# A change to a kernel

A Trainium2 kernel in Tile for eight cores. Each change is traced through the code before it is run; then its result is given, and at the end why.

## The inputs

From the reference program:

~~~python
D_MODEL = 1024
BATCH = 1
SEQ = 128
DEPTH = 2
DEC_BATCH = 1
DEC_SEQ = 512
PAST_LEN = 128
GRID_W = 64
HEAD_DIM = 64
N_HEADS = 8
N_KV_HEADS = 2
ATTN_WIDTH = N_HEADS * HEAD_DIM
KV_WIDTH = N_KV_HEADS * HEAD_DIM
POOL_WIDTH = D_MODEL - ATTN_WIDTH
POOL_WINDOWS = (2, 4, 8, 16)
N_POOL_GROUPS = 4
POOL_GROUP_DIM = POOL_WIDTH // N_POOL_GROUPS
IN_WIDTH = ATTN_WIDTH + 2 * KV_WIDTH + POOL_WIDTH
D_FF = 2816
CONV_WIDTH = 3
Q_BLOCK = 128
ROPE_THETA = 10000.0
EPS = 1e-6
N_MOD = 6
kernel_name = 'hybrid_attn_pool_diffusion_trunk'
_drawn_inputs = setup_float32
def setup_float32(seed: int = 0) -> dict:
    key = jax.random.key(0)
    ks = jax.random.split(key, 24)
    nrm = jax.random.normal
    f32 = jnp.float32
    d = D_MODEL
    return {
        'x_prompt': nrm(ks[0], (BATCH, SEQ, d), f32),
        'x_sample': nrm(ks[1], (DEC_BATCH, DEC_SEQ, d), f32),
        'cache_k': nrm(ks[2], (DEC_BATCH, DEPTH, PAST_LEN, N_KV_HEADS, HEAD_DIM), f32),
        'cache_v': nrm(ks[3], (DEC_BATCH, DEPTH, PAST_LEN, N_KV_HEADS, HEAD_DIM), f32),
        'c': nrm(ks[4], (DEC_BATCH, d), f32),
        'c_ctx': nrm(ks[5], (d,), f32),
        'w_mod': nrm(ks[6], (DEPTH, d, N_MOD * d), f32) * (0.5 * d ** -0.5),
        'b_mod': nrm(ks[7], (DEPTH, N_MOD * d), f32) * 0.01,
        'norm1_g': 1.0 + 0.05 * nrm(ks[8], (DEPTH, d), f32),
        'w_in': nrm(ks[9], (DEPTH, d, IN_WIDTH), f32) * d ** -0.5,
        'q_norm_g': 1.0 + 0.05 * nrm(ks[10], (DEPTH, HEAD_DIM), f32),
        'k_norm_g': 1.0 + 0.05 * nrm(ks[11], (DEPTH, HEAD_DIM), f32),
        'w_pool': nrm(ks[12], (DEPTH, N_POOL_GROUPS, POOL_GROUP_DIM, POOL_GROUP_DIM), f32) * POOL_GROUP_DIM ** -0.5,
        'pool_scale': 1.0 + 0.05 * nrm(ks[13], (DEPTH, POOL_WIDTH), f32),
        'w_out': nrm(ks[14], (DEPTH, d, d), f32) * d ** -0.5,
        'norm2_g': 1.0 + 0.05 * nrm(ks[15], (DEPTH, d), f32),
        'w_up': nrm(ks[16], (DEPTH, d, 2 * D_FF), f32) * d ** -0.5,
        'conv_w': nrm(ks[17], (DEPTH, CONV_WIDTH, 2 * D_FF), f32) * CONV_WIDTH ** -0.5,
        'conv_b': nrm(ks[18], (DEPTH, 2 * D_FF), f32) * 0.01,
        'w_down': nrm(ks[19], (DEPTH, D_FF, d), f32) * D_FF ** -0.5,
        'final_norm_g': 1.0 + 0.05 * nrm(ks[20], (d,), f32),
    }
def setup_float32(seed=0):
    import zlib
    import numpy as np
    out = dict(_drawn_inputs(seed))
    spreads = {}
    factors = {'cache_k': 8.0,
     'cache_v': 6.665,
     'b_mod': 3.696,
     'q_norm_g': 8.0,
     'pool_scale': 3.926,
     'conv_b': 8.0}
    for name, (base, spread) in spreads.items():
        noise = np.random.default_rng([zlib.crc32(name.encode()), seed]).standard_normal(out[name].shape)
        drawn = base * np.exp(spread * noise) if base else spread * noise
        out[name] = __import__('jax').numpy.asarray(drawn.astype(out[name].dtype))
    for name, factor in factors.items():
        out[name] = (out[name] * factor).astype(out[name].dtype)
    return out
def setup_inputs():
    return {k: jnp.asarray(v).astype(jnp.bfloat16) for k, v in setup_float32(0).items()}
~~~

## The kernel

This version passes the check below.

~~~python
import numpy as np
from concourse import mybir
import concourse.bass as bass
BF = mybir.dt.bfloat16
F32 = mybir.dt.float32
HF = mybir.dt.float16
F32R = mybir.dt.float32r
AF = mybir.ActivationFunctionType
OP = mybir.AluOpType
AX = mybir.AxisListType
PSUM = bass.MemoryType.PSUM
EPS = 1e-6
NT = 640
CH = [(0, 256, 0), (256, 256, 0), (512, 128, 1)]
GROUPS = [list(range(8))]
MW = [128, 128, 96]
def input_shard_spec():
    eight = ("core_a", "core_b", "hbm")
    return {
        "x_sample": (None, None, eight),
        "x_prompt": (None, None, eight),
        "c": (None, eight),
        "c_ctx": (eight,),
        "w_mod": (None, eight, None),
        "norm1_g": (None, eight),
        "norm2_g": (None, eight),
        "final_norm_g": (eight,),
        "w_out": (None, None, eight),
        "w_down": (None, eight, None),
        "cache_k": (None, None, None, "core_a", None),
        "cache_v": (None, None, None, "core_a", None),
    }
def _tables():
    import ml_dtypes
    bf = ml_dtypes.bfloat16
    ident = np.eye(128, dtype=np.float32)
    blk = np.zeros((128, 128), np.float32)
    blk[:64, :64] = 1.0 / 64
    blk[64:, 64:] = 1.0 / 64
    perm = np.zeros((128, 128), np.float32)
    for m in range(128):
        if (m % 32) < 16:
            perm[m + 16, m] = -1.0
        else:
            perm[m - 16, m] = 1.0
    t = np.arange(512)
    inv = (10000.0 ** (-np.arange(16, dtype=np.float32) / 16)).astype(np.float32)
    pos = np.stack([(t // 64), (t % 64)]).astype(np.float32)
    ang = np.zeros((128, 512), np.float32)
    for p in range(128):
        d = p % 64
        ang[p] = pos[d // 32] * inv[d % 16]
    cos, sin = np.cos(ang), np.sin(ang)
    pb = np.zeros((4, 128, 6, 128), np.float32)
    def band(w, L):
        m = np.zeros((L, L), np.float32)
        for q in range(L):
            lo, hi = max(q - w // 2, 0), min(q + (w - w // 2), L)
            m[lo:hi, q] = 1.0 / (hi - lo)
            m[q, q] -= 1.0
        return m
    for gi, w in enumerate((2, 4, 8, 16)):
        m = band(w, 512)
        pb[gi, :, 0] = m[0:128, 0:128]
        pb[gi, :, 1] = m[128:256, 128:256]
        pb[gi, :, 2] = m[384:512, 384:512]
        pb[gi, :, 3] = m[0:128, 128:256]
        pb[gi, :, 4] = m[256:384, 128:256]
        pb[gi, :, 5] = band(w, 128)
    small = np.concatenate([ident, blk, perm], axis=1)
    trig = np.concatenate([cos, sin], axis=1)
    return small.astype(bf), trig.astype(np.float16), pb.reshape(512, 768).astype(np.float16)
class _InOrder:
    def __init__(self, tc, engine):
        self._tc, self._engine = tc, engine
    def __getattr__(self, name):
        call = getattr(self._engine, name)
        def run(*args, **kw):
            return self._tc.keep_in_program_order(call(*args, **kw))
        return run
def kernel(tc, ins, outs):
    nc = tc.nc
    V, S, T = (_InOrder(tc, e) for e in (nc.vector, nc.scalar, nc.tensor))
    G, SP = _InOrder(tc, nc.gpsimd), nc.sync
    small_np, trig_np, pool_np = _tables()
    d_small = nc.inline_tensor(small_np, name="tab_small")
    d_trig = nc.inline_tensor(trig_np, name="tab_trig")
    d_pool = nc.inline_tensor(pool_np, name="tab_pool")
    pid = SP.partition_id()
    kvh = pid // 4
    pgrp = pid // 2
    import contextlib
    es = contextlib.ExitStack()
    with es:
        cp = es.enter_context(tc.tile_pool(name="const", bufs=1))
        wp = es.enter_context(tc.tile_pool(name="work", bufs=2))
        pm = es.enter_context(tc.tile_pool(name="pm", bufs=4, space=PSUM))
        ps2 = es.enter_context(tc.tile_pool(name="ps2", bufs=2, space=PSUM))
        def ct(shape, dt, name, tag=None):
            return cp.tile(shape, dt, name=name, tag=tag or name)
        def table(name):
            S.preload_act_table_set(name)
        def tab(inst):
            return inst
        def scoped(label):
            def deco(fn):
                def run(*a):
                    tag = "_".join(str(v) for v in a if isinstance(v, int))
                    with nc.named_scope(f"{label}_{tag}"):
                        return fn(*a)
                return run
            return deco
        chain = {"after": None, "prev": [], "depth": 2}
        sync = mybir.DependencyInfo(mybir.DependencyClass.Sync, mybir.DependencyReason.DATA)
        def load(out, in_):
            d = SP.dma_start(out=out, in_=in_)
            if chain["after"] is not None:
                tc.add_manual_dep(d.ins, chain["after"].ins.name, sync, reason="later load")
                depth = chain["depth"]
                if len(chain["prev"]) >= depth:
                    tc.add_manual_dep(d.ins, chain["prev"][-depth].ins.name, sync, reason="few loads in flight")
                chain["prev"].append(d)
        crow = ct([2, 128], BF, "crow")
        SP.dma_start(out=crow[0:1, :], in_=ins["c"][:, :])
        SP.dma_start(out=crow[1:2, :], in_=ins["c_ctx"].rearrange("(o f) -> o f", o=1))
        tbl = ct([128, 384], BF, "tbl")
        SP.dma_start(out=tbl[:], in_=d_small[:, :])
        ident, blk, perm = tbl[:, 0:128], tbl[:, 128:256], tbl[:, 256:384]
        xown = ct([128, 5, 128], BF, "xown")
        SP.dma_start(out=xown[:, 0:4, :], in_=ins["x_sample"][0].rearrange("(j p) f -> p j f", p=128))
        SP.dma_start(out=xown[:, 4, :], in_=ins["x_prompt"][0])
        wmod = [ct([128, 6144], BF, "wmod0", "wmod"), None]
        def load_wmod(l, j0, j1):
            load(out=wmod[l][:, j0 * 1024:j1 * 1024], in_=ins["w_mod"][l][:, j0 * 1024:j1 * 1024])
        load_wmod(0, 0, 1)
        load_wmod(0, 1, 2)
        ov = ct([19, 128], BF, "ov")
        G.dma_start(out=ov[12:14, :], in_=ins["norm1_g"][:, :])
        SP.dma_start(out=ov[0:12, :], in_=ins["b_mod"].rearrange("l (j f) -> (l j) f", f=1024)[:, bass.ds(pid * 128, 128)])
        G.dma_start(out=ov[14:16, :], in_=ins["norm2_g"][:, :])
        G.dma_start(out=ov[16:17, :], in_=ins["final_norm_g"].rearrange("(o f) -> o f", o=1))
        G.dma_start(out=ov[17:19, 0:64], in_=ins["q_norm_g"][:, :])
        G.dma_start(out=ov[17:19, 64:128], in_=ins["k_norm_g"][:, :])
        win = [ct([128, 8, 512], BF, "win0")]
        wup = [ct([128, 8, 704], BF, "wup0")]
        wdn = [ct([128, 3, 1024], BF, "wdn0")]
        weff = [ct([128, 8, 128], HF, f"weff{l}") for l in range(2)]
        wo2 = [ct([128, 4, 128], BF, "wo20", "wo2")]
        wo1 = [ct([128, 8, 128], BF, "wo10", "wo1")]
        wpl = [ct([128, 4, 128], BF, "wpl0", "wpl")]
        crk_t = ct([128, 2, 64], BF, "crk")
        vuc_t = ct([128, 2, 128], BF, "vuc")
        kgb_t = ct([128, 2, 64], BF, "kgb")
        crk = [crk_t[:, l, :] for l in range(2)]
        vuc = [vuc_t[:, l, :] for l in range(2)]
        kgb = [kgb_t[:, l, :] for l in range(2)]
        cv = ct([8, 704], BF, "cv")
        psr = ct([8, 128], BF, "psr")
        def load_qk(l):
            w = ins["w_in"][l].rearrange("(k p) f -> p k f", p=128)
            load(out=win[l][:, :, 0:64], in_=w[:, :, bass.ds(pid * 64, 64)])
            load(out=win[l][:, :, 64:128], in_=w[:, :, bass.ds(kvh * 64 + 512, 64)])
        def load_vu(l):
            w = ins["w_in"][l].rearrange("(k p) f -> p k f", p=128)
            load(out=win[l][:, :, 128:192], in_=w[:, :, bass.ds(kvh * 64 + 640, 64)])
            load(out=win[l][:, :, 192:256], in_=w[:, :, bass.ds(pid * 64 + 768, 64)])
        def load_kv_all(l):
            w = ins["w_in"][l].rearrange("(k p) f -> p k f", p=128)
            load(out=win[l][:, :, 256:512], in_=w[:, :, 512:768])
        def load_out(l):
            w = ins["w_out"][l]
            load(out=wo1[l][64:128, :, :], in_=w[0:512, :].rearrange("(r c) n -> c r n", c=64))
            load(out=wo2[l][:], in_=w[512:1024, :].rearrange("(g d) n -> d g n", d=128))
            load(out=wpl[l][:], in_=ins["w_pool"][l].rearrange("g c d -> c g d"))
        def load_up(l):
            w = ins["w_up"][l].rearrange("(k p) f -> p k f", p=128)
            for h in range(2):
                for k in (0, 4):
                    load(out=wup[l][:, k:k + 4, h * 352:h * 352 + 352], in_=w[:, k:k + 4, bass.ds(pid * 352 + h * 2816, 352)])
        def load_down(l):
            load(out=wdn[l][:, 0:2, :], in_=ins["w_down"][l, 0:256, :].rearrange("(k p) f -> p k f", p=128))
            load(out=wdn[l][0:96, 2, :], in_=ins["w_down"][l, 256:352, :])
        trig = ct([128, 1024], HF, "trig")
        ptab = ct([128, 6, 128], HF, "ptab")
        load_qk(0)
        for h in range(2):
            SP.dma_start(out=cv[0:6, h * 352:h * 352 + 352], in_=ins["conv_w"].rearrange("l c f -> (l c) f")[:, bass.ds(pid * 352 + h * 2816, 352)])
            SP.dma_start(out=cv[6:8, h * 352:h * 352 + 352], in_=ins["conv_b"][:, bass.ds(pid * 352 + h * 2816, 352)])
        def load_rest(l):
            load_kv_all(l)
        eps_t = ct([128, 1], F32, "eps_t")
        V.memset(eps_t[:], EPS)
        lnb = ct([128, 1], F32, "lnb")
        V.memset(lnb[:], 0.0)
        V.memset(lnb[0:64, :], float(np.log(0.125)))
        ones_c = ct([128, 1], BF, "ones_c")
        V.memset(ones_c[:], 1.0)
        ones8 = ct([8, 128], F32R, "ones8")
        V.memset(ones8[:].bitcast(F32), 1.0)
        X = ct([128, NT], F32, "X")
        kT = [ct([65, 640], HF, f"kT{l}") for l in range(2)]
        kTp = [ct([65, 128], HF, f"kTp{l}") for l in range(2)]
        qT = [ct([65, NT], HF, f"qT{l}") for l in range(2)]
        vu = [ct([128, 5, 192], HF, f"vu{l}") for l in range(2)]
        nmp = ct([128, 5, 65], HF, "nmp")
        Z = [ct([128, 514], HF, f"Z{m}") for m in range(6)]
        Zp = [ct([128, 130], HF, f"Zp{m}") for m in range(6)]
        def init_rest():
            V.memset(nmp[:], 0.0)
            for m in range(6):
                V.memset(Z[m][:, 0:514:513], 0.0)
                V.memset(Zp[m][:, 0:130:129], 0.0)
            for l in range(2):
                V.memset(kT[l][64:65, :], 1.0)
                V.memset(kTp[l][64:65, :], 1.0)
                V.memset(vu[l][:, :, 0:64], 1.0)
                V.memset(vuc_t[:, l, 0:64], 1.0)
        def per_chunk(fn):
            return [fn(ci, c) for ci, c in enumerate(CH)]
        mod_r = [ct([128, 8, 4], F32, "modr0"), ct([128, 8, 8], F32, "modr1"), ct([128, 8, 12], F32, "modr2")]
        mix_r = [per_chunk(lambda ci, c: ct([128, 8, c[1]], HF, f"mixr_{ci}"))] * 2
        ag2_r = [per_chunk(lambda ci, c: ct([128, 8, c[1]], HF, f"ag2r_{ci}"))] * 2
        ag2_q = [per_chunk(lambda ci, c: ct([8, c[1]], F32R, f"ag2q_{ci}"))] * 2
        dn_r = [per_chunk(lambda ci, c: ct([128, 8, c[1]], HF, f"dnr_{ci}"))] * 2
        ag1_q = per_chunk(lambda ci, c: ct([8, c[1]], F32R, f"ag1q_{ci}"))
        fin_b = per_chunk(lambda ci, c: ct([128, 4 * (c[1] // 128) * 130], F32, f"finr_{ci}"))
        ag1_r = [fin_b[ci][:, 0:4 * W].bitcast(HF).rearrange("p (r w) -> p r w", r=8) for ci, (t0, W, s) in enumerate(CH)]
        fin_r = [fin_b[ci][:].rearrange("p (r w) -> p r w", r=8) for ci, (t0, W, s) in enumerate(CH)]
        sh8 = [ct([128, 8, 12], F32, f"sh8{l}") for l in range(2)]
        shared = [t[:] for t in mod_r + sh8]
        for grp in (mix_r[0], ag2_r[0], ag2_q[0], dn_r[0], ag1_q, fin_b):
            shared += [t[:] for t in grp]
        cc = es.enter_context(tc.collective(replica_groups=GROUPS, shared_outs=shared, sems=44))
        sems = iter(cc.sems)
        def ag(dst, src):
            sem = next(sems)
            inc = cc.remote_dma_broadcast_einops(dst[:], src, remote_sem=sem, repeat="R p f -> S p R f")
            cc.wait_inc(sem, inc, acquire=[dst[:]])
        def ag_row(dst, src):
            sem = next(sems)
            inc = cc.remote_dma_broadcast_einops(dst[:], src, remote_sem=sem, repeat="R p f -> S (R p) f")
            cc.wait_inc(sem, inc, acquire=[dst[:]])
        def a2a(dst, src):
            sem = next(sems)
            inc = cc.remote_dma_broadcast_einops(dst[:], src, remote_sem=sem, rearrange="R p S f -> S p R f")
            cc.wait_inc(sem, inc, acquire=[dst[:]])
        def mm(out, lhsT, rhs, k, n):
            return T.matmul(out, lhsT, rhs, start=(k == 0), stop=(k == n - 1))
        def bank(name="acc"):
            return pm.tile([128, 512], F32, name=name, tag="acc")
        csil = ct([2, 128], HF, "csil")
        table("silu_and_others")
        tab(S.activation(csil[:], crow[:], AF.Silu))
        table("natural_log_exp_and_others")
        p = bank()
        mm(p[:, 0:2], csil[:], ident[0:2, 0:2], 0, 1)
        sT = ct([128, 2], HF, "sT")
        V.tensor_copy(sT[:], p[:, 0:2])
        ovT = ct([128, 19], F32, "ovT")
        m = [ct([128, 6, 2], F32, f"m{l}") for l in range(2)]
        @scoped('mod_send')
        def mod_send(l, j0, j1, i):
            n = j1 - j0
            pj = bank()
            for r in range(8):
                for j in range(n):
                    c = (r * n + j) * 2
                    o = (j0 + j) * 1024 + r * 128
                    mm(pj[:, c:c + 2], wmod[l][:, o:o + 128], sT[:], 0, 1)
            ms = wp.tile([128, 8, 12], F32, name="ms", tag="ms")
            V.tensor_copy(ms[:, :, 0:2 * n], pj[:, 0:16 * n].rearrange("p (r f) -> p r f", r=8))
            a2a(mod_r[i], ms[:, :, 0:2 * n])
        @scoped('mod_recv')
        def mod_recv(l, j0, j1, i):
            n = j1 - j0
            red = wp.tile([128, 12], F32, name="red", tag="red")
            V.tensor_reduce(red[:, 0:2 * n], mod_r[i][:].rearrange("p r f -> p f r"), AX.X, OP.add)
            V.tensor_tensor(
                m[l][:, j0:j1, :],
                red[:, 0:2 * n].rearrange("p (j s) -> p j s", s=2),
                ovT[:, 6 * l + j0:6 * l + j1].unsqueeze(2).to_broadcast([128, n, 2]),
                OP.add,
            )
        G1 = [ct([128, 2], F32, f"G1{l}") for l in range(2)]
        G2 = [ct([128, 2], F32, f"G2{l}") for l in range(2)]
        def prep_ov():
            p = bank()
            mm(p[:, 0:19], ov[:], ident[0:19, 0:19], 0, 1)
            V.tensor_copy(ovT[:], p[:, 0:19])
        cw = ct([128, 6, 8], F32, "cw")
        cosg = [ct([128, 512], HF, f"cosg{l}") for l in range(2)]
        permg = [ct([128, 128], HF, f"permg{l}") for l in range(2)]
        pscT = ct([128, 8], F32, "pscT")
        @scoped('prep_att')
        def prep_att(l):
            V.tensor_scalar(cosg[l][:], trig[:, 0:512], ovT[:, 17 + l:18 + l], None, OP.mult)
            V.tensor_scalar(permg[l][:], perm, ovT[:, 17 + l:18 + l], None, OP.mult)
        @scoped('prep_crk')
        def prep_crk(l):
            p = bank()
            mm(p[0:64, 0:128], crk[l], ident, 0, 1)
            V.tensor_copy(kT[l][0:64, 0:128], p[0:64, 0:128])
        wplT = [None, None]
        wos = [None, None]
        @scoped('prep_pool')
        def prep_pool(l):
            if l == 0:
                p = bank()
                mm(p[:, 0:8], psr[:], ident[0:8, 0:8], 0, 1)
                V.tensor_copy(pscT[:], p[:, 0:8])
            G.tensor_copy(weff[l][64:128, :, :], wo1[l][64:128, :, :])
            wos[l] = wp.tile([128, 4, 128], HF, name="wos", tag="wos", bufs=1)
            for g in range(4):
                G.tensor_scalar(wos[l][:, g, :], wo2[l][:, g, :], pscT[:, 4 * l + g:4 * l + g + 1], None, OP.mult)
        def prep_out(l):
            p = bank()
            for g in range(4):
                mm(p[:, g * 128:(g + 1) * 128], wpl[l][:, g, :], ident, 0, 1)
            wplT[l] = wp.tile([128, 4, 128], HF, name="wplT", tag="wplT", bufs=1)
            S.activation(wplT[l][:].rearrange("p g d -> p (g d)"), p[:], AF.Copy)
            yield
            for hh in range(2):
                p = bank()
                for r in range(4 * hh, 4 * hh + 4):
                    g, half = r // 2, r % 2
                    mm(p[0:64, (r % 4) * 128:(r % 4 + 1) * 128], wplT[l][:, g, half * 64:half * 64 + 64], wos[l][:, g, :], 0, 1)
                dst = weff[l][0:64, 4 * hh:4 * hh + 4, :].rearrange("p r n -> p (r n)")
                if hh == l:
                    S.activation(dst, p[0:64, :], AF.Copy)
                else:
                    V.tensor_copy(dst, p[0:64, :])
            yield
        def mcol(mt):
            return (mt // 3) * 352 + (mt % 3) * 128
        @scoped('prep_cw')
        def prep_cw():
            p = bank()
            for mt in range(6):
                w = MW[mt % 3]
                mm(p[0:w, mt * 8:mt * 8 + 8], cv[:, mcol(mt):mcol(mt) + w], ident[0:8, 0:8], 0, 1)
            pc = p[:, 0:48].rearrange("p (h i e) -> p h i e", h=2, i=3)
            cc = cw[:].rearrange("p (h i) e -> p h i e", h=2)
            V.tensor_copy(cc[:, :, 0:2, :], pc[:, :, 0:2, :])
            V.tensor_copy(cc[0:96, :, 2:3, :], pc[0:96, :, 2:3, :])
        class Stage:
            def __init__(self, label, gen):
                self.label, self.gen = label, gen
            def __call__(self, n=1):
                out = None
                for _ in range(n):
                    with nc.named_scope(self.label):
                        out = next(self.gen)
                return out
            def rest(self):
                with nc.named_scope(self.label):
                    for _ in self.gen:
                        pass
        def stage(label):
            def deco(fn):
                def make(*a):
                    tag = "_".join(str(v) for v in a if isinstance(v, int))
                    return Stage(f"{label}_{tag}", fn(*a))
                return make
            return deco
        PREP_OUT = stage('prep_out')(prep_out)
        def warm(n):
            p = bank("warm")
            for _ in range(n):
                T.matmul(p[:], ident, trig[:, 0:512], start=True, stop=True)
        @stage('P')
        def P(l, ci, h):
            t0, W, s = CH[ci]
            def vu_tile(j):
                jt = t0 // 128 + j
                p = bank("pvu")
                for k in range(8):
                    mm(p[:, 0:128], h[:, k, j * 128:(j + 1) * 128], win[l][:, k, 128:256], k, 8)
                if s:
                    V.tensor_copy(vu[l][:, jt, 64:192], p[:, 0:128])
                else:
                    S.activation(vu[l][:, jt, 64:192], p[:, 0:128], AF.Copy)
            p = bank("pqk")
            for k in range(8):
                mm(p[:, 0:W], win[l][:, k, 0:128], h[:, k, :], k, 8)
            y = wp.tile([128, W], HF, name="y", tag=f"y{W}")
            if s:
                V.tensor_copy(y[:], p[:, 0:W])
            else:
                S.activation(y[:], p[:, 0:W], AF.Copy)
            sq = wp.tile([128, W], BF, name="sq", tag=f"sq{W}")
            V.tensor_tensor(sq[:], y[:], y[:], OP.mult)
            yield
            vu_tile(0)
            yield
            pms = bank("pms")
            mm(pms[:, 0:W], blk, sq[:], 0, 1)
            ln = wp.tile([128, W], F32, name="ln", tag=f"ln{W}")
            rs = wp.tile([128, W], HF, name="rs", tag=f"rs{W}")
            S.activation(ln[:], pms[:, 0:W], AF.Ln, bias=eps_t[:])
            S.activation(rs[:], ln[:], AF.Exp, bias=lnb[:], scale=-0.5)
            t1 = wp.tile([128, W], HF, name="t1", tag=f"t1{W}")
            if s == 0:
                prot = bank("prot")
                mm(prot[:, 0:W], permg[l][:], y[:], 0, 1)
                t2 = wp.tile([128, W], HF, name="t2", tag=f"t2{W}")
                V.tensor_tensor(t1[:], y[:], cosg[l][:, t0:t0 + W], OP.mult)
                V.tensor_tensor(t2[:], prot[:, 0:W], trig[:, 512 + t0:512 + t0 + W], OP.mult)
                V.tensor_tensor(t1[:], t1[:], t2[:], OP.add)
                kd = kT[l][0:64, 128 + t0:128 + t0 + W]
            else:
                V.tensor_scalar(t1[:], y[:], ovT[:, 17 + l:18 + l], None, OP.mult)
                kd = kTp[l][0:64, 0:W]
            V.tensor_tensor(kd, t1[64:128, :], rs[64:128, :], OP.mult)
            V.tensor_tensor(qT[l][0:64, t0:t0 + W], t1[0:64, :], rs[0:64, :], OP.mult)
            yield
            if s == 0:
                vu_tile(1)
                yield
            else:
                p = bank("pkv")
                for k in range(8):
                    mm(p[:, 0:256], h[:, k, :], win[l][:, k, 256:512], k, 8)
                kv = wp.tile([128, 256], F32, name="kv", tag="kv", bufs=1)
                S.activation(kv[:], p[:, 0:256], AF.Copy)
                yield
                kvo = wp.tile([128, 256], BF, name="kvo", tag="kvo", bufs=1)
                ksq = wp.tile([128, 128], F32, name="ksq", tag="ksq", bufs=1)
                kss = wp.tile([128, 2], F32, name="kss", tag="kss")
                for hh in range(2):
                    S.activation(ksq[:, hh * 64:hh * 64 + 64], kv[:, hh * 64:hh * 64 + 64], AF.Square, accum_out=kss[:, hh:hh + 1])
                S.activation(kss[:], kss[:], AF.Ln, bias=eps_t[:], scale=1.0 / 64)
                S.activation(kss[:], kss[:], AF.Exp, scale=-0.5)
                G.tensor_copy(kvo[:, 128:256], kv[:, 128:256])
                for hh in range(2):
                    V.scalar_tensor_tensor(kvo[:, hh * 64:hh * 64 + 64], kv[:, hh * 64:hh * 64 + 64], kss[:, hh:hh + 1], kgb[l], OP.mult, OP.mult)
                SP.dma_start(out=outs[2][0, l].rearrange("t h d -> t (h d)"), in_=kvo[:, 0:128])
                SP.dma_start(out=outs[3][0, l].rearrange("t h d -> t (h d)"), in_=kvo[:, 128:256])
                yield
        @stage('ATT')
        def ATT(l, ci):
            t0, W, s = CH[ci]
            nq = W // 128
            nk = 640 if s == 0 else 128
            nkt = nk // 128
            keys = kT[l] if s == 0 else kTp[l]
            for j in range(nq):
                jt = t0 // 128 + j
                sc = ps2.tile([128, 640], F32, name="sc", tag="wide")
                q = qT[l][0:64, jt * 128:(jt + 1) * 128]
                T.matmul(sc[:, 0:min(nk, 512)], q, keys[0:64, 0:min(nk, 512)], start=True, stop=True)
                if nk > 512:
                    T.matmul(sc[:, 512:640], q, keys[0:64, 512:640], start=True, stop=True)
                V.tensor_reduce(nmp[:, jt, 64:65], sc[:, 0:nk], AX.X, OP.max, negate=True)
                yield
            pn = bank("pn")
            for j in range(nq):
                jt = t0 // 128 + j
                T.matmul(pn[0:65, j * 128:(j + 1) * 128], nmp[:, jt, :], ident, start=True, stop=True)
            if ci == 1:
                V.tensor_copy(qT[l][64:65, t0:t0 + W], pn[64:65, 0:W])
            else:
                S.activation(qT[l][64:65, t0:t0 + W], pn[64:65, 0:W], AF.Copy)
            yield
            PT = wp.tile([128, nkt, W], HF, name="PT", tag=f"PT{s}", bufs=2 - s)
            qa = qT[l][0:65, t0:t0 + W]
            for j0 in range(0, nkt, 2):
                n = min(2, nkt - j0)
                p = bank("pst")
                for j in range(j0, j0 + n):
                    T.matmul(p[:, (j - j0) * W:(j - j0 + 1) * W], keys[0:65, j * 128:(j + 1) * 128], qa, start=True, stop=True)
                S.activation(PT[:, j0:j0 + n, :], p[:, 0:n * W].rearrange("p (j w) -> p j w", w=W), AF.Exp)
                yield
            po = bank("po")
            for j in range(nkt):
                if s == 0:
                    vv = vuc[l][:, 0:128] if j == 0 else vu[l][:, j - 1, 0:128]
                else:
                    vv = vu[l][:, 4, 0:128]
                mm(po[:, 0:W], vv, PT[:, j, :], j, nkt)
            ln = wp.tile([128, W], F32, name="aln", tag=f"ln{W}")
            rec = wp.tile([128, W], F32, name="rec", tag=f"rec{W}")
            S.activation(ln[64:128, :], po[0:64, 0:W], AF.Ln)
            S.activation(rec[64:128, :], ln[64:128, :], AF.Exp, scale=-1.0)
            V.tensor_tensor(msgs[ci][64:128, :], po[64:128, 0:W], rec[64:128, :], OP.mult)
            ag(mix_r[l][ci], msgs[ci][:])
            yield
        msgs = [ct([128, W], HF, f"msg{ci}") for ci, (t0, W, s) in enumerate(CH)]
        @stage('POOL')
        def POOL(l, ci):
            t0, W, s = CH[ci]
            pp = bank("pp")
            for j in range(W // 128):
                jt = t0 // 128 + j
                if s:
                    srcs = [(4, 5)]
                else:
                    srcs = [(jt, 0 if jt == 0 else 2 if jt == 3 else 1)]
                    if jt > 0:
                        srcs.append((jt - 1, 3))
                    if jt < 3:
                        srcs.append((jt + 1, 4))
                for i, (sj, b) in enumerate(srcs):
                    mm(pp[0:64, j * 128:(j + 1) * 128], vu[l][:, sj, 128:192], ptab[:, b, :], i, len(srcs))
            if s:
                V.tensor_copy(msgs[ci][0:64, :], pp[0:64, 0:W])
            else:
                S.activation(msgs[ci][0:64, :], pp[0:64, 0:W], AF.Copy)
            yield
        @stage('SQ')
        def SQ(ci, dstq):
            t0, W, s = CH[ci]
            xq = wp.tile([128, W], BF, name="xq", tag=f"xq{W}")
            S.activation(xq[:], X[:, t0:t0 + W], AF.Square)
            pq = bank("pq")
            mm(pq[0:1, 0:W], ones_c[:], xq[:], 0, 1)
            qr = wp.tile([1, W], F32R, name="qr", tag=f"qr{W}")
            last = S.activation(qr[:], pq[0:1, 0:W], AF.Copy)
            ag_row(dstq, qr[:])
            yield last
        @stage('H')
        def H(ci, Gs, sh, dst, dstq):
            t0, W, s = CH[ci]
            pr = bank("pr")
            mm(pr[:, 0:W], ones8[:], dstq[:], 0, 1)
            ln = wp.tile([128, W], F32, name="rln", tag=f"ln{W}")
            rb = wp.tile([128, W], F32, name="rb", tag=f"rec{W}")
            S.activation(ln[:], pr[:, 0:W], AF.Ln, bias=eps_t[:], scale=1.0 / 1024)
            S.activation(rb[:], ln[:], AF.Exp, scale=-0.5)
            yield
            xs = wp.tile([128, W], F32, name="xs", tag=f"xs{W}")
            V.scalar_tensor_tensor(xs[:], X[:, t0:t0 + W], Gs[:, s:s + 1], rb[:], OP.mult, OP.mult)
            hs = wp.tile([128, W], HF, name="hs", tag=f"hs{W}")
            last = V.tensor_scalar(hs[:], xs[:], sh[:, s:s + 1], None, OP.add)
            ag(dst, hs[:])
            yield last
        @stage('XS')
        def XS(ci, Gs, dst):
            t0, W, s = CH[ci]
            hs = wp.tile([128, W], HF, name="hs", tag=f"hs{W}")
            last = V.tensor_scalar(hs[:], X[:, t0:t0 + W], Gs[:, s:s + 1], None, OP.mult)
            ag(dst, hs[:])
            yield last
        @stage('N')
        def N(ci, dst, dstq, shs, j):
            t0, W, s = CH[ci]
            pr = bank("pr")
            mm(pr[:, 0:W], ones8[:], dstq[:], 0, 1)
            ln = wp.tile([128, W], F32, name="rln", tag=f"ln{W}")
            rb = wp.tile([128, W], HF, name="rbh", tag=f"rbh{W}")
            S.activation(ln[:], pr[:, 0:W], AF.Ln, bias=eps_t[:], scale=1.0 / 1024)
            S.activation(rb[:], ln[:], AF.Exp, scale=-0.5)
            yield
            for a in (0, 2, 4, 6):
                d = dst[:, a:a + 2, :]
                V.tensor_tensor(d, d, rb[:].unsqueeze(1).to_broadcast([128, 2, W]), OP.mult)
                c = 2 * j + s
                V.tensor_scalar(dst[:, a, :], dst[:, a, :], shs[:, a, c:c + 1], None, OP.add)
                S.activation(dst[:, a + 1, :], dst[:, a + 1, :], AF.Identity, bias=shs[:, a + 1, c:c + 1])
            yield
        @stage('O')
        def O(l, ci):
            t0, W, s = CH[ci]
            p = bank("po2")
            for k in range(8):
                mm(p[:, 0:W], weff[l][:, k, :], mix_r[l][ci][:, k, :], k, 8)
            V.scalar_tensor_tensor(X[:, t0:t0 + W], p[:, 0:W], m[l][:, 2, s:s + 1], X[:, t0:t0 + W], OP.mult, OP.add)
            yield
        C0 = [ct([128, 640], HF, f"C0_{mt}") for mt in range(6)]
        act = [ct([128, NT], HF, f"act{i}") for i in range(3)]
        first_u = []
        @stage('U')
        def U(l, ci):
            t0, W, s = CH[ci]
            h = ag2_r[l][ci]
            o = 512 if s else 0
            a, b = (0, W) if s else (0, 255) if t0 == 0 else (255, 512)
            n = b - a
            def finish(i):
                w = MW[i]
                sl = wp.tile([128, 264], HF, name="sl", tag="sl")
                S.activation(sl[0:w, 0:n], C0[i][0:w, o + a:o + b], AF.Silu)
                V.tensor_tensor(act[i][0:w, o + a:o + b], sl[0:w, 0:n], C0[3 + i][0:w, o + a:o + b], OP.mult)
            for i in range(3):
                w = MW[i]
                for half in range(2):
                    mt = half * 3 + i
                    p = bank("pu")
                    for k in range(8):
                        first_u.append(mm(p[0:w, 0:W], wup[l][:, k, mcol(mt):mcol(mt) + w], h[:, k, :], k, 8))
                    z = Z[mt] if s == 0 else Zp[mt]
                    zt = t0 if s == 0 else 0
                    S.activation(z[0:w, 1 + zt:1 + zt + W], p[0:w, 0:W], AF.Copy)
                    S.activation(C0[mt][0:w, t0:t0 + W], p[0:w, 0:W], AF.Identity, bias=cw[0:w, mt, 6 + l:7 + l], scale=cw[0:w, mt, 3 * l + 1:3 * l + 2])
                    cx = C0[mt][0:w, o + a:o + b]
                    for tap in (0, 2):
                        V.scalar_tensor_tensor(cx, z[0:w, a + tap:b + tap], cw[0:w, mt, 3 * l + tap:3 * l + tap + 1], cx, OP.mult, OP.add)
                    if half == 0 and i == 2:
                        finish(0)
                        if ci:
                            finish(1)
                    yield
            if not ci:
                finish(1)
            finish(2)
            yield
        @stage('D')
        def D(l, ci):
            t0, W, s = CH[ci]
            src = mix_r[l][ci]
            for mp in range(4):
                p = bank("pd")
                for mi in range(2):
                    mo = mp * 2 + mi
                    for k in range(3):
                        w = MW[k]
                        mm(p[:, mi * W:(mi + 1) * W], wdn[l][0:w, k, mo * 128:(mo + 1) * 128], act[k][0:w, t0:t0 + W], k, 3)
                o = src[:, 2 * mp:2 * mp + 2, 0:W]
                i = p[:, 0:2 * W].rearrange("p (m w) -> p m w", w=W)
                if mp % 2:
                    S.activation(o, i, AF.Copy)
                else:
                    V.tensor_copy(o, i)
                if mp == 3:
                    a2a(dn_r[l][ci], src[:, :, 0:W])
                yield
        @stage('R')
        def R(l, ci):
            t0, W, s = CH[ci]
            p = bank("prd")
            for k in range(8):
                mm(p[:, 0:W], ident, dn_r[l][ci][:, k, :], k, 8)
            V.scalar_tensor_tensor(X[:, t0:t0 + W], p[:, 0:W], m[l][:, 5, s:s + 1], X[:, t0:t0 + W], OP.mult, OP.add)
            yield
        @stage('FIN')
        def FIN(ci):
            t0, W, s = CH[ci]
            n = W // 128
            xg = wp.tile([128, W], HF, name="xg", tag=f"hs{W}")
            V.tensor_scalar(xg[:], X[:, t0:t0 + W], ovT[:, 16:17], None, OP.mult)
            xq = wp.tile([128, W], BF, name="xq", tag=f"xq{W}")
            S.activation(xq[:], X[:, t0:t0 + W], AF.Square)
            fm = wp.tile([128, 130], F32, name="fm", tag="fm", bufs=3)
            p = bank("pf")
            pq = bank("pfq")
            for j in range(n):
                mm(p[:, j * 128:(j + 1) * 128], xg[:, j * 128:(j + 1) * 128], ident, 0, 1)
            for j in range(n):
                mm(pq[:, j:j + 1], xq[:, j * 128:(j + 1) * 128], ones_c[:], 0, 1)
            S.activation(fm[:, 0:W // 2].bitcast(HF), p[:, 0:W], AF.Copy)
            V.tensor_copy(fm[:, W // 2:W // 2 + n], pq[:, 0:n])
            ag(fin_r[ci], fm[:, 0:W // 2 + n])
            yield
            fr = fin_r[ci]
            ss = wp.tile([128, 2], F32, name="ss", tag="ss")
            V.tensor_reduce(ss[:, 0:n], fr[:, :, W // 2:W // 2 + n].rearrange("p r n -> p n r"), AX.X, OP.add)
            rr = wp.tile([128, 2], F32, name="rr", tag="rr")
            S.activation(rr[:, 0:n], ss[:, 0:n], AF.Ln, bias=eps_t[:], scale=1.0 / 1024)
            S.activation(rr[:, 0:n], rr[:, 0:n], AF.Exp, scale=-0.5)
            for j in range(n):
                ot = wp.tile([128, 8, 128], BF, name="ot", tag="ot", bufs=4)
                src = fr[:, :, j * 64:(j + 1) * 64].bitcast(HF)
                V.tensor_scalar(ot[:, 0:5, :], src[:, 0:5, :], rr[:, j:j + 1], None, OP.mult)
                S.activation(ot[:, 5:8, :], src[:, 5:8, :], AF.Copy, scale=rr[:, j:j + 1])
                dst = outs[0][0] if s else outs[1][0, t0 + j * 128:t0 + (j + 1) * 128, :]
                SP.dma_start(out=dst, in_=ot[:].rearrange("p r f -> p (r f)"))
            yield
        @stage('ENTRY')
        def ENTRY(ci):
            t0, W, s = CH[ci]
            p = bank("px")
            for j in range(W // 128):
                mm(p[:, j * 128:(j + 1) * 128], xown[:, t0 // 128 + j, :], ident, 0, 1)
            V.tensor_copy(X[:, t0:t0 + W], p[:, 0:W])
            yield
        A1, A2, B = 0, 1, 2
        def h1(l, ci):
            return H(ci, G1[l], m[l][:, 0, :], ag1_r[ci], ag1_q[ci])
        def h2(l, ci):
            return H(ci, G2[l], m[l][:, 3, :], ag2_r[l][ci], ag2_q[l][ci])
        def go(*stages):
            out = None
            for st in stages:
                out = st(2) if st.label[0] == "H" else st()
            return out
        go(ENTRY(A1), ENTRY(A2), ENTRY(B))
        go(SQ(A1, ag1_q[A1]))
        mod_send(0, 0, 2, 0)
        go(SQ(A2, ag1_q[A2]))
        prep_ov()
        chain["after"], chain["depth"] = go(SQ(B, ag1_q[B])), 8
        load_vu(0)
        load(out=trig[:], in_=d_trig[:, :])
        G.dma_start(out=crk_t[:], in_=ins["cache_k"][0, :, :, 0, :].rearrange("l t d -> t l d"))
        G.dma_start(out=vuc_t[:, :, 64:128], in_=ins["cache_v"][0, :, :, 0, :].rearrange("l t d -> t l d"))
        mod_recv(0, 0, 2, 0)
        V.tensor_scalar(G1[0][:], m[0][:, 1, :], 1.0, ovT[:, 12:13], OP.add, OP.mult)
        last_h = go(h1(0, A1), h1(0, A2), h1(0, B))
        init_rest()
        prep_att(0)
        chain["after"], chain["depth"] = last_h, 3
        load(out=ptab[:], in_=d_pool[bass.ds(pgrp * 128, 128), :].rearrange("p (b t) -> p b t", t=128))
        load_out(0)
        for j in range(2, 6):
            load_wmod(0, j, j + 1)
        load_up(0)
        load_rest(0)
        G.dma_start(out=kgb_t[:].rearrange("p l d -> p (l d)"), in_=ins["k_norm_g"].rearrange("l d -> (l d)").partition_broadcast(128))
        G.dma_start(out=psr[:], in_=ins["pool_scale"].rearrange("l (g d) -> (l g) d", d=128))
        for l in range(2):
            if l == 0:
                pa1 = P(l, A1, ag1_r[A1])
                pa1(4)
            pa2, pb = P(l, A2, ag1_r[A2]), P(l, B, ag1_r[B])
            aa1, aa2, ab = ATT(l, A1), ATT(l, A2), ATT(l, B)
            pa2(2)
            prep_crk(l)
            pa2(2)
            if l == 0:
                prep_pool(0)
                prep_att(1)
                po = PREP_OUT(0)
            aa1(2)
            go(POOL(l, A1))
            if l == 0:
                po(1)
                mod_send(0, 2, 6, 1)
            go(POOL(l, A2))
            aa2(1)
            aa1(1)
            aa2(1)
            aa1(2)
            aa2(1)
            aa1(1)
            aa2(1)
            pb(1)
            if l == 0:
                po(1)
            aa1(1)
            aa2(2)
            pb(2)
            aa2(1)
            if l == 0:
                mod_recv(0, 2, 6, 1)
                V.tensor_scalar(G2[0][:], m[0][:, 4, :], 1.0, ovT[:, 14:15], OP.add, OP.mult)
                ag(sh8[0], m[0][:].rearrange("p j s -> p (j s)"))
                prep_cw()
            go(POOL(l, B))
            ab(1)
            na1, ha2, hb = N(A1, ag2_r[l][A1], ag2_q[l][A1], sh8[l], 3), h2(l, A2), h2(l, B)
            go(O(l, A1))
            go(XS(A1, G2[l], ag2_r[l][A1]))
            ab(1)
            go(SQ(A1, ag2_q[l][A1]))
            ab(1)
            go(O(l, A2))
            ab(1)
            pb(1)
            go(SQ(A2, ag2_q[l][A2]))
            na1(2)
            go(O(l, B))
            ha2(2)
            u1, u2, ub = U(l, A1), U(l, A2), U(l, B)
            u1(1)
            go(SQ(B, ag2_q[l][B]))
            if l == 0:
                chain["after"], chain["depth"] = first_u[0], 4
                wmod[1] = ct([128, 6144], BF, "wmod1", "wmod")
                load_wmod(1, 0, 2)
                load_wmod(1, 2, 4)
                load_wmod(1, 4, 6)
                load_down(0)
                wo1.append(ct([128, 8, 128], BF, "wo11", "wo1"))
                wo2.append(ct([128, 4, 128], BF, "wo21", "wo2"))
                wpl.append(ct([128, 4, 128], BF, "wpl1", "wpl"))
                win.append(ct([128, 8, 512], BF, "win1"))
                wup.append(ct([128, 8, 704], BF, "wup1"))
                wdn.append(ct([128, 3, 1024], BF, "wdn1"))
                load_out(1)
                load_qk(1)
                load_vu(1)
                load_rest(1)
            u1(3)
            hb(2)
            pb(1)
            table("silu_and_others")
            u1(2)
            u2(1)
            u1(1)
            if l == 0:
                u2(3)
                mod_send(1, 0, 6, 2)
                u2(2)
            else:
                u2(5)
            d1, d2, db = D(l, A1), D(l, A2), D(l, B)
            ub(1)
            u2(1)
            ub(1)
            if l == 0:
                mod_recv(1, 0, 6, 2)
                ag(sh8[1], m[1][:].rearrange("p j s -> p (j s)"))
                V.tensor_scalar(G1[1][:], m[1][:, 1, :], 1.0, ovT[:, 13:14], OP.add, OP.mult)
                V.tensor_scalar(G2[1][:], m[1][:, 4, :], 1.0, ovT[:, 15:16], OP.add, OP.mult)
                prep_pool(1)
                po = PREP_OUT(1)
            ub(2)
            d1(1)
            ub(1)
            d1(1)
            ub(1)
            d1(2)
            ub(1)
            table("natural_log_exp_and_others")
            d2(4)
            if l == 0:
                na1, na2 = (N(ci, ag1_r[ci], ag1_q[ci], sh8[1], 0) for ci in (A1, A2))
                hb = h1(1, B)
                go(R(l, A1))
                go(XS(A1, G1[1], ag1_r[A1]))
                db(2)
                go(SQ(A1, ag1_q[A1]))
                db(2)
                go(R(l, A2))
                go(XS(A2, G1[1], ag1_r[A2]))
                na1(1)
                go(SQ(A2, ag1_q[A2]))
                po(1)
                na1(1)
                pa1 = P(1, A1, ag1_r[A1])
                pa1(2)
                na2(1)
                pa1(1)
                na2(1)
                pa1(1)
                go(R(l, B))
                po(1)
                go(SQ(B, ag1_q[B]))
                last_h = go(hb)
                chain["after"], chain["depth"] = last_h, 4
                load_up(1)
                load_down(1)
            else:
                f = [FIN(ci) for ci in (A1, A2, B)]
                go(R(l, A1))
                db(4)
                go(f[A1], R(l, A2), f[A2], f[A1], R(l, B), f[B], f[A2], f[B])
~~~

## The check

Each version is built for the chip and then run in the instruction-level simulator with its race detector on. The run must end, and the outputs must be finite and agree with the reference within bounds. A version can fail by a data race, a semaphore race, a deadlock, NaN or inf, wrong values, a read of memory that it has not written, or a refusal by the build. The simulator fills memory that was never written with NaN and refuses most reads of bytes that still belong to an earlier tile. Tile gives a tile its slot at its first write; tiles of one tag take their slots in the order in which the code first writes them, while other ready work may be reordered; a deadlock over slots is found when the kernel is built.

## Change 1, to the kernel above

~~~diff
--- before.py
+++ after.py
@@ -215,6 +215,8 @@
                 V.memset(kTp[l][64:65, :], 1.0)
                 V.memset(vu[l][:, :, 0:64], 1.0)
                 V.memset(vuc_t[:, l, 0:64], 1.0)
+                V.memset(bup[l][:], 0.0)
+            V.memset(ones_r[:], 1.0)
         def per_chunk(fn):
             return [fn(ci, c) for ci, c in enumerate(CH)]
         mod_r = [ct([128, 8, 4], F32, "modr0"), ct([128, 8, 8], F32, "modr1"), ct([128, 8, 12], F32, "modr2")]
@@ -362,7 +364,45 @@
                     return Stage(f"{label}_{tag}", fn(*a))
                 return make
             return deco
+        bqk = [None, ct([128, 1], F32, "bqk1")]
+        bvu = [None, ct([1, 128], HF, "bvu1")]
+        bup = [ct([128, 6], F32, f"bup{l}") for l in range(2)]
+        bcv = [ct([128, 6], F32, f"bcv{l}") for l in range(2)]
+        ones_r = ct([1, 128], HF, "ones_r")
+        def shift_of(l, j):
+            shh = wp.tile([128, 8], HF, name="shh", tag="shh")
+            V.tensor_copy(shh[:], sh8[l][:, :, 2 * j])
+            return shh
+        def bias1(l):
+            shh = shift_of(l, 0)
+            yield
+            p = bank("pb1")
+            for k in range(8):
+                mm(p[:, 0:1], win[l][:, k, 0:128], shh[:, k:k + 1], k, 8)
+            for k in range(8):
+                mm(p[0:1, 128:256], shh[:, k:k + 1], win[l][:, k, 128:256], k, 8)
+            V.tensor_copy(bqk[l][:], p[:, 0:1])
+            V.tensor_copy(bvu[l][:], p[0:1, 128:256])
+            yield
+        def bias2(l):
+            shh = shift_of(l, 3)
+            yield
+            p = bank("pb2")
+            for mt in range(6):
+                w = MW[mt % 3]
+                for k in range(8):
+                    mm(p[0:w, mt:mt + 1], wup[l][:, k, mcol(mt):mcol(mt) + w], shh[:, k:k + 1], k, 8)
+            yield
+            pc = p[:, 0:6].rearrange("p (h i) -> p h i", h=2)
+            bc = bup[l][:].rearrange("p (h i) -> p h i", h=2)
+            V.tensor_copy(bc[:, :, 0:2], pc[:, :, 0:2])
+            V.tensor_copy(bc[0:96, :, 2:3], pc[0:96, :, 2:3])
+            V.tensor_tensor(bcv[l][:], bup[l][:], cw[:, :, 3 * l + 1], OP.mult)
+            V.tensor_tensor(bcv[l][:], bcv[l][:], cw[:, :, 6 + l], OP.add)
+            yield
         PREP_OUT = stage('prep_out')(prep_out)
+        BIAS1 = stage('bias1')(bias1)
+        BIAS2 = stage('bias2')(bias2)
         def warm(n):
             p = bank("warm")
             for _ in range(n):
@@ -370,11 +410,15 @@
         @stage('P')
         def P(l, ci, h):
             t0, W, s = CH[ci]
+            biased = l == 1 and s == 0
             def vu_tile(j):
                 jt = t0 // 128 + j
                 p = bank("pvu")
+                n = 9 if biased else 8
                 for k in range(8):
-                    mm(p[:, 0:128], h[:, k, j * 128:(j + 1) * 128], win[l][:, k, 128:256], k, 8)
+                    mm(p[:, 0:128], h[:, k, j * 128:(j + 1) * 128], win[l][:, k, 128:256], k, n)
+                if biased:
+                    mm(p[:, 0:128], ones_r[:], bvu[l][:], 8, n)
                 if s:
                     V.tensor_copy(vu[l][:, jt, 64:192], p[:, 0:128])
                 else:
@@ -385,6 +429,8 @@
             y = wp.tile([128, W], HF, name="y", tag=f"y{W}")
             if s:
                 V.tensor_copy(y[:], p[:, 0:W])
+            elif biased:
+                S.activation(y[:], p[:, 0:W], AF.Identity, bias=bqk[l][:])
             else:
                 S.activation(y[:], p[:, 0:W], AF.Copy)
             sq = wp.tile([128, W], BF, name="sq", tag=f"sq{W}")
@@ -541,7 +587,7 @@
             ag(dst, hs[:])
             yield last
         @stage('N')
-        def N(ci, dst, dstq, shs, j):
+        def N(ci, dst, dstq):
             t0, W, s = CH[ci]
             pr = bank("pr")
             mm(pr[:, 0:W], ones8[:], dstq[:], 0, 1)
@@ -553,9 +599,6 @@
             for a in (0, 2, 4, 6):
                 d = dst[:, a:a + 2, :]
                 V.tensor_tensor(d, d, rb[:].unsqueeze(1).to_broadcast([128, 2, W]), OP.mult)
-                c = 2 * j + s
-                V.tensor_scalar(dst[:, a, :], dst[:, a, :], shs[:, a, c:c + 1], None, OP.add)
-                S.activation(dst[:, a + 1, :], dst[:, a + 1, :], AF.Identity, bias=shs[:, a + 1, c:c + 1])
             yield
         @stage('O')
         def O(l, ci):
@@ -589,8 +632,12 @@
                         first_u.append(mm(p[0:w, 0:W], wup[l][:, k, mcol(mt):mcol(mt) + w], h[:, k, :], k, 8))
                     z = Z[mt] if s == 0 else Zp[mt]
                     zt = t0 if s == 0 else 0
-                    S.activation(z[0:w, 1 + zt:1 + zt + W], p[0:w, 0:W], AF.Copy)
-                    S.activation(C0[mt][0:w, t0:t0 + W], p[0:w, 0:W], AF.Identity, bias=cw[0:w, mt, 6 + l:7 + l], scale=cw[0:w, mt, 3 * l + 1:3 * l + 2])
+                    zc = z[0:w, 1 + zt:1 + zt + W]
+                    if ci == 0:
+                        S.activation(zc, p[0:w, 0:W], AF.Identity, bias=bup[l][0:w, mt:mt + 1])
+                    else:
+                        S.activation(zc, p[0:w, 0:W], AF.Copy)
+                    S.activation(C0[mt][0:w, t0:t0 + W], p[0:w, 0:W], AF.Identity, bias=cw[0:w, mt, 6 + l:7 + l] if ci else bcv[l][0:w, mt:mt + 1], scale=cw[0:w, mt, 3 * l + 1:3 * l + 2])
                     cx = C0[mt][0:w, o + a:o + b]
                     for tap in (0, 2):
                         V.scalar_tensor_tensor(cx, z[0:w, a + tap:b + tap], cw[0:w, mt, 3 * l + tap:3 * l + tap + 1], cx, OP.mult, OP.add)
@@ -710,9 +757,10 @@
             if l == 0:
                 pa1 = P(l, A1, ag1_r[A1])
                 pa1(4)
-            pa2, pb = P(l, A2, ag1_r[A2]), P(l, B, ag1_r[B])
+                pa2 = P(l, A2, ag1_r[A2])
+                pa2(2)
+            pb = P(l, B, ag1_r[B])
             aa1, aa2, ab = ATT(l, A1), ATT(l, A2), ATT(l, B)
-            pa2(2)
             prep_crk(l)
             pa2(2)
             if l == 0:
@@ -735,9 +783,14 @@
             pb(1)
             if l == 0:
                 po(1)
+            b2 = BIAS2(l)
+            if l:
+                b2(1)
             aa1(1)
             aa2(2)
-            pb(2)
+            if l:
+                b2(2)
+            pb(3)
             aa2(1)
             if l == 0:
                 mod_recv(0, 2, 6, 1)
@@ -746,28 +799,34 @@
                 prep_cw()
             go(POOL(l, B))
             ab(1)
-            na1, ha2, hb = N(A1, ag2_r[l][A1], ag2_q[l][A1], sh8[l], 3), h2(l, A2), h2(l, B)
+            na1, ha2, hb = N(A1, ag2_r[l][A1], ag2_q[l][A1]), h2(l, A2), h2(l, B)
             go(O(l, A1))
+            ab(1)
+            go(SQ(A1, ag2_q[l][A1]))
             go(XS(A1, G2[l], ag2_r[l][A1]))
             ab(1)
-            go(SQ(A1, ag2_q[l][A1]))
+            go(O(l, A2))
+            if l == 0:
+                b2(1)
+            na1(1)
             ab(1)
-            go(O(l, A2))
-            ab(1)
-            pb(1)
             go(SQ(A2, ag2_q[l][A2]))
-            na1(2)
+            if l == 0:
+                b2(1)
+            na1(1)
+            if l == 0:
+                b2(1)
             go(O(l, B))
+            u1, u2, ub = U(l, A1), U(l, A2), U(l, B)
             ha2(2)
-            u1, u2, ub = U(l, A1), U(l, A2), U(l, B)
             u1(1)
             go(SQ(B, ag2_q[l][B]))
-            if l == 0:
-                chain["after"], chain["depth"] = first_u[0], 4
+            u1(3)
+            if l == 0:
+                chain["after"], chain["depth"] = first_u[16], 2
                 wmod[1] = ct([128, 6144], BF, "wmod1", "wmod")
-                load_wmod(1, 0, 2)
-                load_wmod(1, 2, 4)
-                load_wmod(1, 4, 6)
+                for j in range(6):
+                    load_wmod(1, j, j + 1)
                 load_down(0)
                 wo1.append(ct([128, 8, 128], BF, "wo11", "wo1"))
                 wo2.append(ct([128, 4, 128], BF, "wo21", "wo2"))
@@ -779,7 +838,6 @@
                 load_qk(1)
                 load_vu(1)
                 load_rest(1)
-            u1(3)
             hb(2)
             pb(1)
             table("silu_and_others")
@@ -810,32 +868,37 @@
             ub(1)
             d1(2)
             ub(1)
+            d2(4)
             table("natural_log_exp_and_others")
-            d2(4)
-            if l == 0:
-                na1, na2 = (N(ci, ag1_r[ci], ag1_q[ci], sh8[1], 0) for ci in (A1, A2))
+            if l == 0:
+                na1, na2 = (N(ci, ag1_r[ci], ag1_q[ci]) for ci in (A1, A2))
                 hb = h1(1, B)
+                b1 = BIAS1(1)
+                b1(1)
                 go(R(l, A1))
-                go(XS(A1, G1[1], ag1_r[A1]))
                 db(2)
                 go(SQ(A1, ag1_q[A1]))
-                db(2)
+                go(XS(A1, G1[1], ag1_r[A1]))
+                db(1)
+                b1(1)
                 go(R(l, A2))
-                go(XS(A2, G1[1], ag1_r[A2]))
+                db(1)
                 na1(1)
                 go(SQ(A2, ag1_q[A2]))
+                go(XS(A2, G1[1], ag1_r[A2]))
                 po(1)
                 na1(1)
-                pa1 = P(1, A1, ag1_r[A1])
+                pa1, pa2 = P(1, A1, ag1_r[A1]), P(1, A2, ag1_r[A2])
                 pa1(2)
                 na2(1)
-                pa1(1)
                 na2(1)
-                pa1(1)
+                pa1(2)
                 go(R(l, B))
+                go(SQ(B, ag1_q[B]))
                 po(1)
-                go(SQ(B, ag1_q[B]))
+                pa2(1)
                 last_h = go(hb)
+                pa2(1)
                 chain["after"], chain["depth"] = last_h, 4
                 load_up(1)
                 load_down(1)
~~~

### Trace

1. Hunks in order.
 - `init_rest`: memsets of `bup[l]` and `ones_r`.
 - New const tiles `bqk1` [128,1], `bvu1` [1,128], `bup`/`bcv` [128,6] ×2, `ones_r` [1,128]; work tag "shh" (2 slots); generators `bias1` and `bias2`, each using one "acc" bank.
 - `P`: ninth matmul into `p[:, 0:128]`, and a bias on the `y` activation.
 - `N`: signature loses `shs, j`; the shift adds are removed.
 - `U`: biased `z` and `C0` writes for `ci == 0`.
 - Main loop: `pa2`, `pb`, `b2`, `b1` calls moved or added; SQ before XS; loads depend on `first_u[16]` and `wmod` loads go one sixth at a time; the table switch moves after `d2(4)`.

2. Names at call time. `init_rest` is defined before `bup` and `ones_r`, but it is called after `last_h = go(h1(0, A1), ...)`, when both exist in `kernel`. The closure finds them.

3. Generator counts.
 - `bias2` has three yields. For l=0 it gets `b2(1)` three times; for l=1 `b2(1)` then `b2(2)`.
 - `bias1` has two yields and gets two `b1(1)` calls.
 - `P` with s=0 has four: l=0 pa1(4), pa2(2)+(2); l=1 pa1(2)+(2), pa2(1)+(1)+(2).
 - `pb` has five: 1+3+1.
 - `db` has four: 2+1+1 at l=0.
 No StopIteration and no skipped stage.

4. Producers of the matmul operands. `shift_of(0,3)` reads `sh8[0][:, :, 6]`; `ag(sh8[0], ...)` with its wait is issued before `ab(1)` and `b2(1)`. `sh8[1]` is gathered in the l=0 pass before `b1(1)`. `wup[0]` comes from `load_up(0)`, `wup[1]` from `load_up(1)` at the end of l=0, and `win[1]` from `load_qk(1)`/`load_vu(1)`. `bqk[1]` and `bvu[1]` are written by the second `b1(1)`, ahead of `P(1, A1, ...)`. All these have a writer first.

5. PSUM groups in `bias1`. Does the second group's start spoil the first? The eight matmuls into `p[:, 0:1]` finish accumulating before `p[0:1, 128:256]` starts at k=0. The Trainium skill's PSUM page says that `first_mm` clears bits over the bank, not data, so the finished column survives. In `bias2`, column mt=0 runs k=0..7, then mt=1, up to mt=5; each group is complete before the next start. The ninth matmul of `vu_tile` has k=8, n=9: no start, adds onto the open group, and `mm` stops there. Its operands are K=1, [1,128] by [1,128], both fp16. Legal.

6. PSUM slots. The `pb2` bank lives from the second to the third `b2` step. At l=0 only `na1(1)`'s second part stands between, which takes no bank. At l=1 `b2(2)` runs both steps together. Four "acc" slots suffice; no slot cycle arises. Tag "shh" has two slots for three tiles, each read by matmuls already issued before the third is written.

7. Reads of `pb2`. `pc[:, :, 0:2]` covers columns 0, 1, 3, 4, all with MW=128, so 128 partitions were written. `pc[0:96, :, 2:3]` covers columns 2 and 5, where w=96. These match, and the rest of `bup` (partitions 96..127, columns 2 and 5) holds 0.0 from `V.memset(bup[l][:], 0.0)`.

8. The next operand is `cw[:, :, 3 * l + 1]` in `V.tensor_tensor(bcv[l][:], bup[l][:], cw[:, :, 3 * l + 1], OP.mult)`. It spans partitions 0..127 for all six mt. Who writes `cw` at partitions 96..127 for mt=2 and mt=5? `prep_cw` holds the only writes: `V.tensor_copy(cc[:, :, 0:2, :], ...)` gives mt 0, 1, 3, 4 on 128 partitions, and `V.tensor_copy(cc[0:96, :, 2:3, :], ...)` gives mt 2, 5 on partitions 0..95 only. `cw` is a const tile of its own tag with no memset; `init_rest` fills `nmp`, Z edges, kT rows, vu, vuc and now `bup`, `ones_r`, not `cw`.
 At l=0: element [96, 2, 1] (byte offset (2·8+1)·4 = 68 in the row) is read and has never been written; likewise [96..127, 5, 1]. Two columns × 32 partitions = 64 elements. The product 0.0 × NaN is NaN, so the zero in `bup` does not mask it. The following add reads `cw[:, :, 6 + l]` with the same hole.
 Earlier readers avoided it: `U` always takes `cw[0:w, mt, ...]` with w=96 there.

9. Could another instruction fill these bytes? `cw` is allocated by `ct` with bufs=1 and tag "cw", so no other tile shares its slot. No line closes this read.

10. Does the bad value reach an output? `U` reads `bcv[l][0:w, mt:mt + 1]` with w=96 for mt 2 and 5, so final outputs would stay finite. The failure is the read itself, on every core and every schedule.

11. Algebra of the moved shift. For `ci == 0`, z = p + bup and C0 = scale·p + (bup·scale + conv_b), equal to the old h + shift path with zero padding kept at column 0. `P` adds the q/k bias before `sq`, hence before the norm. Values agree up to rounding.

12. Removed and reordered lines. `N` drops only same-core shift adds; the multiply still precedes `U`. Semaphore draws from `sems` keep their number, only SQ and XS swap, in the same order on all cores. A peer's XS into `ag2_r[A1]` at l=1 follows `O(1, A1)`, which needs this core's `mix_r` message, sent after its l=0 U work had fed D. `first_u[16]` exists since u1(1)+u1(3) appends 32 entries. `wmod1` is first written after `mod_send(0, 2, 6, 1)` consumed `wmod0`. Nothing further here.

13. Weighing. The certain fault is the full-height read of `cw` in `bias2` at l=0, reached before any layer-0 `U`. It most likely shows as a read of never-written memory; a report as NaN on the way is the neighbouring possibility, since the fill is NaN. No build refusal, race or deadlock was found ahead of it.

Verdict before the run: it reads memory that it has not written, or goes out of bounds (chance of passing: 8 in 100).

### Result

The version read memory that it had not written, or went out of bounds.

~~~text
concourse.bass_interp.WorkerFailure: Worker process crashed during simulation: 2 (exit code 1), 3 (exit code 1), 4 (exit code 1), 5 (exit code 1)
Worker 2 raised RuntimeError: Attempt to read data for sbuf tensor cw_219 (id: 84) accessed memory that's partially uninitialized
(The other workers' errors are in this exception's `raised`, and on stderr.)
~~~

## Trying a fix

Step 8 already found this fault: the message's `cw_219`, raised by worker 2, is the `cw` tile, and "partially uninitialized" fits its partitions 96..127 at mt 2 and 5. One memset before `prep_cw` supplies both full-height operands of `bias2`.

~~~diff
--- before.py
+++ after.py
@@ -218,4 +218,5 @@
                 V.memset(bup[l][:], 0.0)
             V.memset(ones_r[:], 1.0)
+            V.memset(cw[:], 0.0)
         def per_chunk(fn):
             return [fn(ci, c) for ci, c in enumerate(CH)]
~~~

`init_rest` runs before `prep_cw`, and both write `cw` on the Vector engine in program order, so the real taps overwrite the zeros and 64 rows-by-tile places stay 0.0. Both reads in `bias2` then find written bytes, for each layer. No tile, slot or semaphore is added. What remains is a fault later in the changed schedule or in the moved shift, which the stop at `cw` could have hidden; the trace found none. Chance of passing: 87 in 100.

The patched version passed the check.

The run confirms that the zero fill ends the fault and that no other fault of the change stood behind it in the simulator; the patched version was not run on a chip. The patch ends the read of unwritten bytes: both full-height `cw` operands in `bias2` are now written, and no part of the change is given up. It changes no output, since nothing uses the lanes that the filled corner reaches; it only quiets the check. It costs one more Vector write. Cutting the two `bcv` operations to written partitions, as the two copies into `bc` are cut, would be another place to mend.

## Why change 1 failed

The deciding rule is the check's own: a Vector instruction's read of memory that was never written fails, even where the value is never used. Before the change every read of `cw` stood in `U` and was cut to `cw[0:w, mt, ...]`, with w=96 at mt 2 and 5, so the unwritten corner was never touched.

On a chip the corner would hold old bytes. They reach only `bcv[l]` partitions 96 to 127 of columns 2 and 5, and `U` reads `bcv[l][0:w, mt:mt + 1]` with w=96. Vector lanes are independent along partitions, as the Trainium skill's VectorE page states, so no output would be harmed (not run).

The trace in hindsight. Step 8 decided it: it set the full-height operand against the 96-partition write and counted 2 × 32 = 64 unwritten elements per read, which recounts correctly. Step 9 rightly found no other writer, and step 10 rightly showed that the bad lanes stop in `bcv`.

Step 6 counts the tiles of tag "shh" rightly: `shift_of` runs three times, in `b2` at l=0, `b1`, and `b2` at l=1, and the readers of the first two tiles are issued in the l=0 pass, before the third tile is written.

The pass of the patched version bears out steps 5, 6, 11 and 12 for the simulator.

To carry over. When a change adds or widens a read of a tile, check that earlier writes cover every element that it reads; readers cut to a ragged width such as `0:w` may have hidden a hole. Cut the new read to the written part, or fill the rest before it.
